# A change to a kernel

A Trainium2 kernel in raw Bass. Each change is traced through the code before it is run; then its result is given, and at the end why.

## The inputs

From the reference program:

~~~python
D_MODEL = 1024
BATCH = 1
SEQ = 256
DEPTH = 2
HEAD_DIM = 64
N_HEADS = D_MODEL // HEAD_DIM
SB_HEADS = N_HEADS // 4
DIL_HEADS = N_HEADS - SB_HEADS
DIL_PATTERNS = ((128, 1), (512, 4), (2048, 16))
DIL_GROUP_HEADS = DIL_HEADS // len(DIL_PATTERNS)
OUT_WIDTH = (SB_HEADS + DIL_GROUP_HEADS) * HEAD_DIM
BLOCK = 128
N_BUCKETS = 32
MAX_DISTANCE = 2048
D_FF = 2816
RWKV_HEAD = 64
RWKV_HEADS = D_MODEL // RWKV_HEAD
D_DECAY_LORA = 64
D_AAA_LORA = 64
D_GATE_LORA = 160
NORM_EPS = 1e-6
GN_EPS = 64e-5
NEG_INF = -1e30
N_EVEN = (DEPTH + 1) // 2
N_ODD = DEPTH // 2
GRID_W = 64
CTX_LEN = 256
Q_BLOCK = 128
ROPE_THETA = 10000.0
EPS = 1e-6
N_MOD = 6
N_BRANCH = 3
CONV_DIM = 512
CONV_WIDTH = 31
MLA_HEADS = 8
MLA_Q_RANK = 384
MLA_KV_RANK = 256
MLA_NOPE = 64
MLA_ROPE = 32
MLA_V = 64
MLA_QK = MLA_NOPE + MLA_ROPE
GQA_HEADS = 8
GQA_KV_HEADS = 2
GQA_HEAD_DIM = 64
GQA_GROUP = GQA_HEADS // GQA_KV_HEADS
FFN_CONV_WIDTH = 3
MLA_SCALE = MLA_QK ** -0.5
def setup_inputs(seed=0):
    out = dict(first_inputs(seed))
    for name, value in second_inputs(seed + 1).items():
        if name != "x":
            out[name + "_2"] = value
    return out
def setup_inputs(seed=0):
    import zlib
    import numpy as np
    out = dict(_drawn_inputs(seed))
    spreads = {}
    factors = {'attn_q_norm': 7.578,
     'attn_k_norm': 7.41,
     'rw_w1': 8.0,
     'rw_w2': 8.0,
     'rw_a1': 3.104,
     'rw_a2': 3.08,
     'rw_kk': 5.546,
     'rw_lnx_g': 2.925,
     'rw_lnx_b': 8.0,
     'ctx_2': 4.494,
     'b_mod_2': 5.698,
     'g_norm1_2': 8.0,
     'g_norm2_2': 3.517,
     'b_gate_2': 8.0,
     'conv_dw_b_2': 8.0,
     'conv_ln_g_2': 8.0,
     'conv_ln_b_2': 8.0,
     'g_q_a_2': 8.0,
     'w_q_b_2': 3.815,
     'g_kv_a_2': 8.0,
     'g_mla_q_2': 8.0,
     'g_mla_k_2': 8.0,
     'g_gqa_q_2': 8.0,
     'g_gqa_k_2': 8.0,
     'ffn_dw_b_2': 8.0}
    for name, (base, spread) in spreads.items():
        noise = np.random.default_rng([zlib.crc32(name.encode()), seed]).standard_normal(out[name].shape)
        drawn = base * np.exp(spread * noise) if base else spread * noise
        out[name] = __import__('jax').numpy.asarray(drawn.astype(out[name].dtype))
    for name, factor in factors.items():
        out[name] = (out[name] * factor).astype(out[name].dtype)
    return out
~~~

## The kernel

This version passes the check below. Parts that the changes do not touch are left out, as marked.

~~~python
from contextlib import ExitStack
import concourse.bass as bass
import concourse.mybir as mybir
import numpy as np
F32 = mybir.dt.float32
F32R = mybir.dt.float32r
BF16 = mybir.dt.bfloat16
ALU = mybir.AluOpType
ACT = mybir.ActivationFunctionType
AX_X = mybir.AxisListType.X
P = 128
D = 1024
KT = D // P
S = 256
NT = S // P
HD = 64
FF = 2816
FPAIRS = FF // 256
# ... lines 19 to 21 left out
SB_HEADS, DIL_HEADS, GROUP = 4, 12, 4
# ... lines 23 to 25 left out
CONV, TAPS = 512, 31
QR, KVR = 384, 256
MH, NOPE, ROPE, QK = 8, 64, 32, 96
GH, GKV = 8, 2
DEPTH = 2
ROPE_COLS = 2 * P + 4 * S
FTILES = 3 * FPAIRS
# ... lines 33 to 37 left out
RING = 3
# ... lines 39 to 61 left out
def dilated_valid(head, dist):
    group = head // GROUP
# ... lines 64 to 126 left out
STREAM_H_AT = 29440
# ... lines 128 to 159 left out
def build(nc, d, out, ffn_tiles, stream_tiles):
    tiles = d["weights"].shape[0]
    ctx = ExitStack()
    with ctx:
# ... lines 164 to 195 left out
        latent_parts = [parts("latent_high", 25088, 4, S), parts("latent_low", 26112, 4, S)]
        grouped_parts = [parts("grouped_high", 27264, 4, S), parts("grouped_low", 28288, 4, S)]
        conv_parts = [parts("conv_high", 20992, 4, S), parts("conv_low", 22016, 4, S)]
        branch_parts = [parts("branch_high", 27264, KT, S), parts("branch_low", STREAM_H_AT, KT, S)]
        ps = ctx.enter_context(nc.psum_tensor("ps", [P, 8, 512], F32))
# ... lines 201 to 203 left out
        def C(name, n=P):
            return const[:, CCOL[name]:CCOL[name] + n]
        def carve(at, *shape, parts=P):
            n = int(np.prod(shape))
            v = arena[0:parts, at:at + n]
            if len(shape) == 2:
                v = v.rearrange("p (a b) -> p a b", a=shape[0])
            if len(shape) == 3:
                v = v.rearrange("p (a b c) -> p a b c", a=shape[0], b=shape[1])
            return v
# ... lines 214 to 263 left out
        by_chunk = lambda v: v.rearrange("p m (c t) -> p (m c) t", c=NT)
# ... lines 265 to 267 left out
        T_first = [carve(16384 + 1024 * c, RW_HEADS, HD, parts=HD) for c in range(NT)]
        Tt = [carve(18432, RW_HEADS, P), spare[:, 0, :].rearrange("p (n t) -> p n t", n=RW_HEADS)]
        MATRICES = NT * RW_HEADS
# ... lines 271 to 299 left out
        rden = carve(10468, 2, 2)
        rope = carve(10472, ROPE_COLS)
        rot_m, rot_g = rope[0:QK, 0:QK], rope[:, P:2 * P]
        cos_m, sin_m, cos_g, sin_g = [rope[:, 2 * P + S * i:2 * P + S * (i + 1)] for i in range(4)]
        k_m = carve(11752, MH, 2 * S)
        k_g = carve(15848, 2 * S)
        v_m = carve(16360, 2 * NT, MH * HD)
        v_g = carve(18408, 2 * NT, P)
        gates = carve(18944, 24, S)
        q_m = carve(25088, MH, S)
        q_g = carve(27136, 4, S)
        qa = carve(28160, 3, S)
        kva = carve(28928, 2, S)
        branches = carve(5240, KT, S)
        glu = carve(2048, 4, S + TAPS - 1)
        glu_gate = carve(3192, 4, S)
        conv = carve(4216, 4, S)
        sq_g = carve(5240, 5, S)
        stds = carve(6520, 2, S)
# ... lines 319 to 327 stand in the diff
                   dict(i=2, x=cx, cond=1, layer=1, slot=0, rope=False, full=False, ready="c_ready", need=2),
                   dict(i=3, x=x[:], cond=0, layer=1, slot=S, rope=True, full=True, ready="x_ready", need=8)]
        NORMS = {0: 6, 1: 8, 2: 10, 3: 11}
        FULL = {0: 0, 1: 1, 3: 2}
        HEADS = MH + GH
        MM_STREAM, MM_KEYS = 43, 8
        mm_first = 8 + 27
# ... lines 335 to 346 left out
        mod_in = [sem(f"mod_loaded{i}") for i in range(2)]
        NAMES = """freed const_loaded x_loaded gate_scaled normed_high normed_low squares_added zero_set act_step dve_step pool_step
            sq_ready ss_ready std_ready h_ready x_ready gate_ready up_ready gate_used act_ready last_act down_done bank_done h_scaled
            mm_ready mm_evac proj_ready side_in bias_mm bias_row bias_out bias_ready flip_ready flip_used
            v_ready v_evac qk_sq qk_normed merged_high merged_low sb_z sb_abs sb_log sb_sp sb_neg sb_cum sb_arg sb_w sb_o merged_ready
            dl_s dl_max dl_e dl_p dl_t dl_pt dl_o out_done
            kept_h mix_ready rw_pow rw_decay rw_factor rw_factors rw_sq table_ss table_sqrt table_inverse table_spread rw_r_out rw_rk rw_side bonus_sum bonus_done
# ... lines 354 to 360 stand in the diff
        @block.sync
        def _(sp):
            sp.dma_start(x[:], d["x"].rearrange("p (k t) -> p k t", k=KT)).then_inc(s["x_loaded"], 16)
            sp.dma_start(vec[:], d["vec"]).then_inc(s["x_loaded"], 16)
            for t in range(2):
                sp.dma_start(ring[:, t, :], d["weights"][t]).then_inc(loaded[t], 16)
            sp.dma_start(const[:], d["const"]).then_inc(s["const_loaded"], 16)
            sp.dma_start(ring[:, 2, :], d["weights"][2]).then_inc(loaded[2], 16)
            def refill(first, count, sem, at, step):
                rounds = count // RING
                if rounds > 1:
                    with sp.Fori(0, rounds) as r:
                        for t in range(RING):
                            to = (first + t) % RING
                            sp.wait_ge(sem, at + step * t + r * (step * RING))
                            sp.dma_start(ring[:, to, :], d["weights"][bass.ds(first + RING + t + r * RING, 1)].rearrange("a p n -> (a p) n"))\
                              .then_inc(loaded[to], 16)
                for t in range(rounds * RING if rounds > 1 else 0, count):
                    to = (first + t) % RING
                    sp.wait_ge(sem, at + step * t)
                    sp.dma_start(ring[:, to, :], d["weights"][first + RING + t]).then_inc(loaded[to], 16)
# ... lines 382 to 385 left out
            def behind_halves(t):
                split = t["halves"]
                both = lambda tile: 2 * tile in split and 2 * tile + 1 in split
# ... lines 389 to 401 left out
                refill(t["tile"] + again, upto - again, s["half_low"], t["half"] + split.index(2 * again) + 2, 2)
# ... lines 403 to 417 left out
        def _(pool):
            nc.gpsimd.memset(zero_row[:], 0.0).then_inc(s["zero_set"], 1)
            def ffn(n):
                if n == 0:
                    pool.wait_ge(s["const_loaded"], 16)
                if n == MOD_FFNS - 1:
                    pool.wait_ge(s["y_ready"], 1)
                    pool.dma_start(cx.rearrange("p k t -> p (k t)"), d["ctx"]).then_inc(s["side_in"], 16)
                    pool.dma_start(rope, d["rope"]).then_inc(s["side_in"], 16)
                if n:
                    pool.wait_ge(s["x_ready"], (0, 2, 3, 5)[n] * QUARTERS)
                for c in range(2):
                    pool.dma_start(cond_row[c], d["cond"][:, c * D:(c + 1) * D].broadcast_to((P, D))).then_inc(s["cond_in"], 16)
# ... lines 431 to 477 left out
        def _(pe):
# ... lines 479 to 514 left out
            def ffn(n, h_need, ahead=None):
                base, t0, u0 = n * FPAIRS, ffn_tiles[n], n * FTILES
# ... lines 517 to 594 left out
                def down(t, i, buf, j, last=False):
                    pe.wait_ge(s["act_ready"], base + j + 1)
# ... lines 597 to 615 left out
                def pair(half, i, of):
                    t, j = 2 + 3 * half, 2 * i + half
                    bank = 2 * ((half + 1) % 2)
                    project(t, i, bank, of).then_inc(s["gate_ready"], 1)
                    if plain and half == 0 and isinstance(i, int):
                        pe.wait_ge(s["std_ready"], h_need)
                    project(t + 1, i, bank + 1, of).then_inc(s["up_ready"], 1)
# ... lines 623 to 726 left out
            def attention():
# ... lines 728 to 793 left out
                def scores(js):
                    for j in js:
                        if j >= 2:
                            pe.wait_ge(s["dl_pt"], j - 1)
                    for g in range(3):
                        for part in range(2):
                            for j in js:
                                at, r, hh = 1 + 3 * ((j + 1) % 2) + g, rows_of(j), GROUP * g + j
                                q, k = qk[r, 4 + hh // 2, :], qk[r, 10 + hh // 2, :]
                                if part == 0:
                                    pe.matmul(ps[:, at, 0:P], q[:, 0:P], k[:, 0:P], start=True, stop=True)
                                    continue
                                mm = pe.matmul(ps[:, at, P:SBW], q[:, P:S], k, start=True, stop=True)
                                if g == 2:
                                    mm.then_inc(s["dl_s"], 1)
# ... lines 809 to 1189 left out
            def latent_key_sums(t):
                pe.wait_ge(s["mk_sq"], t["i"] + 1)
# ... lines 1192 to 1194 left out
                mm.then_inc(s["mk_ss"], 1)
            def stream(t):
                i, full, slot = t["i"], t["full"], t["slot"]
                flat = lambda v: v.rearrange("p a b -> p (a b)")
# ... lines 1199 to 1224 left out
                if full:
                    def query_sums(at):
# ... lines 1227 to 1229 left out
                        elif at < 14:
                            b, tt = (at - 6) // 2, at % 2
                            to = 2 + 4 * b + tt
# ... lines 1233 to 1243 left out
                for p in range(MH // 4):
# ... lines 1245 to 1252 left out
                for k in range(2):
                    wv = w.take(4)
                    for tt in range(NT):
# ... lines 1256 to 1264 left out
                if full:
                    n = FULL[i]
                    pe.wait_ge(s["mq_sq"], n + 1)
                    def head_sums(at):
                        mm = pe.matmul(ps[:, 6, at:at + 1], halves_of(sq[0:QK, at // 2, :], at % 2), C("ones", 1)[0:QK], start=True, stop=True)
                        if at == 2 * MH - 1:
                            mm.then_inc(s["mq_ss"], 1)
                    split_one((0, 1), among=head_sums)
                    split_pairs(1)
                    pe.wait_ge(s["q_summed"], n + 1)
                latent_key_sums(t)
                gates_at()
                if t["rope"]:
                    r = 2 * t["layer"]
                    pe.wait_ge(s["mk_std"], i + 1)
                    for b in range(4):
                        mm = pe.matmul(ps[0:QK, 4 + b, :], rot_m, flat(q_m[0:QK, 2 * b:2 * b + 2, :]), start=True, stop=True)
                    mm.then_inc(s["rot_m_done"], 1)
                    gates_at()
                    pe.wait_ge(s["in_normed"], 2 * i + 2)
                    pe.wait_ge(s["rot_used"], r + 1)
                    for b in range(2):
                        pe.matmul(ps[:, 4 + b, :], rot_g, flat(q_g[:, 2 * b:2 * b + 2, :]), start=True, stop=True)
                    pe.matmul(ps[:, 6, 0:S], rot_g, k_g[:, slot:slot + S], start=True, stop=True).then_inc(s["rot_m_done"], 1)
                    gates_at()
                    pe.wait_ge(s["mk_normed"], i + 1)
                    pe.wait_ge(s["rot_used"], r + 2)
                    for b in range(4):
                        mm = pe.matmul(ps[0:QK, 4 + b, :], rot_m, k_m[0:QK, 2 * b:2 * b + 2, slot:slot + S], start=True, stop=True)
                    mm.then_inc(s["rot_m_done"], 1)
# ... lines 1295 to 1297 left out
                keys = slot + S
                base = HEADS * n
                def head(j):
                    if j < MH:
                        return q_m[0:QK, j, :], k_m[0:QK, j, 0:keys], j // 2, j % 2
                    b, half = (j - MH) // 2, (j - MH) % 2
                    r = slice(half * HD, (half + 1) * HD)
                    return q_g[r, b, :], k_g[r, 0:keys], b, half
                two_banks = lambda j: 2 * ((j + 2) % 3)
                def scores(j):
# ... lines 1308 to 1318 stand in the diff
                                              prob[:, j % 2, tt, c * P:(c + 1) * P], C("ident"))
                    mm.then_inc(s["at_t"], 1)
                def weigh(j, part):
                    pe.wait_ge(s["at_pt"], base + j + 2)
                    if j == MH // 2 and 0 in part:
                        pe.wait_ge(s["mm_evac"], mm_n[0])
                    if j == MH and 0 in part:
                        pe.wait_ge(s["part_high"], 8 * n + 1)
                    for c in part:
                        for i in (j, j + 1):
                            _, _, b, half = head(i)
                            o = ps[half * HD:(half + 1) * HD, 6 + b // 2, (b % 2) * S:(b % 2 + 1) * S]
                            v = v_m[:, c, i * HD:(i + 1) * HD] if i < MH else v_g[:, c, half * HD:(half + 1) * HD]
                            mm = pe.matmul(o, v, pT[i % 4][:, c, :], start=(c == 0), stop=(c == keys // P - 1), skip_group_check=True)
                            if c == keys // P - 1:
                                mm.then_inc(s["at_o"], 1)
                chunks = range(keys // P)
# ... lines 1336 to 1344 left out
                            mm_n[0] += 1
                pe.wait_ge(s["roped"], n + 1)
                scores(0)
                gate_blocks(0, 5)
                pe.wait_ge(s["mm_evac"], mm_n[0])
                scores(1)
                scores(2)
# ... lines 1352 to 1365 stand in the diff
                        for k in range(4):
                            mm = pe.matmul(ps[:, 4, 0:S], C("ones"), conv[:, k, :], start=(k == 0), stop=(k == 3))
                        mm.then_inc(s["glu_sum"], 1)
                    if behind == 2:
                        pe.wait_ge(s["glu_sq"], n + 1)
                        for k in range(4):
                            mm = pe.matmul(ps[:, 5, 0:S], C("ones"), sq[:, k, :], start=(k == 0), stop=(k == 3))
                        mm.then_inc(s["glu_ss"], 1)
                def branch(number, moving, behind=None):
                    pe.wait_ge(s["part_low"], 7 * n + number)
# ... lines 1376 to 1386 left out
                branch(1, latent_parts, behind=channel_sums)
                branch(2, grouped_parts)
# ... lines 1389 to 1397 left out
                pe.wait_ge(s["part_low"], 7 * n + 5)
# ... lines 1399 to 1403 left out
                for q in (2, 3):
                    pe.wait_ge(s["part_low"], 7 * n + 4 + q)
# ... lines 1406 to 1433 left out
        def _(actv):
# ... lines 1435 to 1445 left out
            def norm_root(n, bank, which):
                actv.wait_ge(s["ss_ready"], n + 1)
                a(std[:, which, 0:S], ps[:, bank, 0:S], ACT.Sqrt, bias=NORM_EPS, scale=1.0 / D).then_inc(s["std_ready"], 1)
# ... lines 1449 to 1461 left out
            def splitter(n):
                t0 = ffn_tiles[n]
                def high(t, i=0):
                    at, to = (t0 + t) % RING, (t0 + t) % 2
# ... lines 1466 to 1468 left out
                    for cols in (slice(0, TILE // 2), slice(TILE // 2, TILE)):
                        a(w_parts[:, to, 0, cols], ring[:, at, cols], ACT.Copy).then_inc(s["w_high"], 1)
# ... lines 1471 to 1474 left out
            def ffn(n, h_need, need, ahead=None):
                base = n * FPAIRS
# ... lines 1477 to 1493 left out
                def step(j, buf, i, t, tiles=3):
                    actv.wait_ge(s["gate_ready"], base + j + 1)
                    actv.wait_ge(s["act_ready"], base + j - 1)
# ... lines 1497 to 1524 left out
                if ahead:
                    actv.wait_ge(s["up_ready"], base + FPAIRS)
# ... lines 1527 to 1533 left out
            def high_halves(t, upto):
                while halves[0] < t["half"] + upto:
                    u = halves[0]
                    tile, half = divmod(t["halves"][u - t["half"]], 2)
                    tile += t["tile"]
                    actv.wait_ge(loaded[tile % RING], 16 * (tile // RING + 1))
                    if u >= 3:
                        actv.wait_ge(s["half_used"], u - 1)
                    a(half_parts[:, u % 3, 0, :], ring[:, tile % RING, half * HALF:(half + 1) * HALF], ACT.Copy).then_inc(s["half_high"], 1)
                    halves[0] += 1
            def attention():
# ... lines 1545 to 1548 left out
                def pair(p):
# ... lines 1550 to 1554 left out
                def root(i):
                    actv.wait_ge(s["table_ss"], i + 1)
                    a(qk_root[i], ps[0:ROOTS, 4, 0:S], ACT.Sqrt, bias=NORM_EPS, scale=1.0 / HD).then_inc(s["table_sqrt"], 1)
# ... lines 1558 to 1578 left out
                a(z_abs, ps[:, 4:8, 0:SBW], ACT.Abs, scale=SCALE).then_inc(s["sb_abs"], 1)
# ... lines 1580 to 1621 left out
            def rwkv(h_need):
# ... lines 1623 to 1638 left out
                def keys(p):
# ... lines 1640 to 1666 left out
                a(shrink, cum, ACT.Exp, scale=DECAY).then_inc(s["rw_decay"], 1)
# ... lines 1668 to 1773 left out
                a(head_root, ps[0:ROOTS, 4, 0:S], ACT.Sqrt, bias=GN_EPS, scale=1.0 / HD).then_inc(s["table_sqrt"], 1)
# ... lines 1775 to 1777 left out
            def conv_ffn(n, t):
                base, at = n * FPAIRS, (n - 4) * FPAIRS
                high, _ = splitter(n)
                def step(j, buf, i, t, first=False):
                    def side_out(side, need, done):
                        actv.wait_ge(s[need], base + j + 1)
# ... lines 1784 to 1790 left out
                    if not first:
                        actv.wait_ge(s["act_ready"], base + j - 1)
# ... lines 1793 to 1813 left out
                if ahead:
                    actv.wait_ge(s["up_ready"], base + FPAIRS)
# ... lines 1816 to 1820 left out
            def stream(t):
# ... lines 1822 to 1854 left out
                if i == 3:
                    actv.wait_ge(s["mk_normed"], 3)
# ... lines 1857 to 1859 left out
                a(v_g[:, slot // P:slot // P + NT, :], ps[:, mm_n[0] % 4, :].rearrange("p (m t) -> p m t", m=2)[:, :, 0:P], ACT.Copy)\
# ... lines 1861 to 1865 left out
                if full:
                    high_halves(t, 20)
                actv.wait_ge(s["in_ss"], i + 1)
                root = lambda dst, src, n: a(dst, src, ACT.Sqrt, bias=NORM_EPS, scale=1.0 / n)
                root(stds[:, 0, :], ps[:, 4, 0:S], KVR)
                root(stds[:, 1, :], ps[:, 7, 0:S], HD).then_inc(s["in_std"], 1)
                if not full:
                    high_halves(STREAMS[3], 1)
                    norm_root(NORMS[3], 5, 1)
                    high_halves(STREAMS[3], 2)
                if full:
                    evac(glu[:, 0:2, TAPS // 2:TAPS // 2 + S])
                    evac(glu[:, 2:4, TAPS // 2:TAPS // 2 + S])
                    for p in range(MH // 2):
                        evac(q_m[0:QK, 2 * p:2 * p + 2, :], rows=slice(0, QK), square=sq[0:QK, 2 * p:2 * p + 2, :],
                             squared="mq_sq" if p == MH // 2 - 1 else None, gain=V("g_mla_q", l)[0:QK])
                if full:
                    high_halves(t, 22)
                for p in range(MH // 4):
# ... lines 1885 to 1888 left out
                for tt in range(NT):
# ... lines 1890 to 1902 left out
                if full:
                    n = FULL[i]
                    high_halves(t, 24)
                    actv.wait_ge(s["mq_ss"], n + 1)
                actv.wait_ge(s["mm_evac"], mm_n[0])
                a(sq[0:QK], k_m[0:QK, :, slot:slot + S], ACT.Square).then_inc(s["mk_sq"], 1)
                if not full:
                    high_halves(STREAMS[3], 4)
                if full:
                    merge_gates(0, 2)
                    actv.wait_ge(s["q_summed"], n + 1)
                    a(q_scale, q_sum[:, 0:2 * HEADS], ACT.Sqrt)
                actv.wait_ge(s["in_normed"], 2 * i + 2)
                actv.wait_ge(s["mk_ss"], i + 1)
                root(std_flat, sums, QK).then_inc(s["mk_std"], 1)
                if full:
                    merge_gates(2, 9)
                    high_halves(t, 45)
                    actv.wait_ge(s["glu_gated"], n + 1)
                if not full:
# ... lines 1923 to 1936 stand in the diff
                    actv.wait_ge(s["at_t"], base + j + 1)
                    if j >= 4:
# ... lines 1939 to 1956 stand in the diff
                high_halves(t, 49)
                actv.wait_ge(s["glu_ss"], n + 1)
                root(std[:, 0, 0:S], ps[:, 5, 0:S], CONV).then_inc(s["glu_std"], 1)
                high_halves(t, 52)
                actv.wait_ge(s["glu_norm"], n + 1)
                for k in range(4):
                    link.mark(a(conv[:, k, :], conv[:, k, :], ACT.Silu, bias=V("conv_ln_b", 4 * l + k), scale=V("conv_ln_g", 4 * l + k)))
                link.wait()
                a(conv_parts[0][:], conv, ACT.Copy).then_inc(s["part_high"], 1)
                high_halves(t, 55)
                for p in range(4):
                    high_halves(t, min(56 + p, 58))
                    actv.wait_ge(s["branch_sum"], 4 * n + p + 1)
                    a(branch_parts[0][:, 2 * p:2 * p + 2, :], branches[:, 2 * p:2 * p + 2, :], ACT.Copy).then_inc(s["part_high"], 1)
                high_halves(t, 64)
# ... lines 1972 to 1979 left out
            high_halves(FIRST, 2)
# ... lines 1981 to 1993 left out
        def _(dve):
            link = Link(dve, s["dve_step"])
            tt, ts, stt = nc.vector.tensor_tensor, nc.vector.tensor_scalar, nc.vector.scalar_tensor_tensor
            def norm(n, src, gain):
                dve.wait_ge(s["std_ready"], n + 1)
                link(nc.vector.reciprocal(rstd[:, 0, 0:S], std[:, 0, 0:S]))
# ... lines 2000 to 2003 left out
            def splitter(n):
# ... lines 2005 to 2007 left out
                def low(t, i=0, halves=range(2)):
                    at, to = (t0 + t) % RING, (t0 + t) % 2
                    for half in halves:
                        cols = slice(half * TILE // 2, (half + 1) * TILE // 2)
                        dve.wait_ge(s["w_high"], 2 * (u0 + t) + half + 1 + 12 * i)
                        minus(w_parts[:, to, 1, cols], ring[:, at, cols], w_parts[:, to, 0, cols]).then_inc(s["w_low"], 1)
# ... lines 2014 to 2062 left out
            def ffn(n, h_need, then=None, ahead=None):
                base = n * FPAIRS
# ... lines 2065 to 2084 left out
                def scale_gate(j):
                    dve.wait_ge(s["gate_ready"], base + j + 1)
                    tt(halves_of(silu_g[:, j, :]), halves_of(ps[:, 2 * j, :]), inverse, ALU.mult).then_inc(s["gate_scaled"], 1)
                def scaled_activation(j):
                    dve.wait_ge(s["gate_used"], base + j + 1)
                    link(tt(halves_of(silu_g[:, j, :]), halves_of(silu_g[:, j, :]), inverse, ALU.mult))
                    dve.wait_ge(s["up_ready"], base + j + 1)
                    activation(j, j, silu_g[:, j, :], ps[:, 2 * j + 1, :], True)
                def step(j, buf, i, t, mod=False):
# ... lines 2094 to 2096 left out
                    dve.wait_ge(s["gate_used"], base + j + 1)
                    dve.wait_ge(s["up_ready"], base + j + 1)
# ... lines 2099 to 2154 left out
                for b in range(4):
# ... lines 2156 to 2159 left out
                    else:
                        dve.wait_ge(s["down_done"], base + FPAIRS)
# ... lines 2162 to 2190 left out
            def attention():
# ... lines 2192 to 2194 left out
                flat = lambda v: v.rearrange("p a b -> p (a b)")
# ... lines 2196 to 2210 left out
                def logits(j):
# ... lines 2212 to 2220 left out
                    ts(m, m, -1.0, None, ALU.mult).then_inc(s["dl_max"], 1)
                def shares(j):
                    L = logit[:, j % 2]
                    dve.wait_ge(s["dl_e"], j + 1)
                    link(nc.vector.reciprocal(den[:, j % 2], den[:, j % 2]))
                    ts(L[:, :, 0:P], L[:, :, 0:P], den[:, j % 2, 0:1], None, ALU.mult)
                    ts(L[:, :, P:SBW], L[:, :, P:SBW], den[:, j % 2, 1:2], None, ALU.mult).then_inc(s["dl_p"], 1)
# ... lines 2228 to 2282 left out
            def rwkv(mm0):
                flat = lambda v: v.rearrange("p a b -> p (a b)")
                wide = lambda name: C(name).unsqueeze(1).broadcast_to((P, 4, P))
                rows = [slice(0, HD), slice(HD, P)]
                pair = lambda v, p: flat(v[:, 2 * p:2 * p + 2, :])
# ... lines 2288 to 2336 left out
                tt(cum, cum, mid.unsqueeze(2).broadcast_to((P, 2 * KT, P + 1)), ALU.subtract).then_inc(s["rw_pow"], 1)
# ... lines 2338 to 2450 left out
                for p in range(4):
                    dve.wait_ge(s["gn_sum"], p + 1)
                    stt(out=pair(y, p), in0=ps[:, 4 + p, :], scalar=-1.0 / HD, in1=pair(y, p), op0=ALU.mult, op1=ALU.add).then_inc(s["gn_mean"], 1)
# ... lines 2454 to 2461 left out
                for p in range(4):
# ... lines 2463 to 2469 left out
                    tt(pair(y, p), pair(y, p), pair(rw_bonus, p), ALU.add).then_inc(s["y_ready"], 1)
# ... lines 2471 to 2487 left out
            def conv_ffn(n, t):
                base, at, l = n * FPAIRS, (n - 4) * FPAIRS, t["layer"]
# ... lines 2490 to 2494 left out
                def step(j, buf, i, t, first=False):
# ... lines 2496 to 2509 left out
                    dve.wait_ge(s["gate_used"], base + j + 1)
# ... lines 2511 to 2538 left out
                def last_step():
# ... lines 2540 to 2546 left out
                    dve.wait_ge(s["gate_used"], base + j + 1)
# ... lines 2548 to 2551 left out
                    for r in range(2):
# ... lines 2553 to 2559 left out
                        if r == 0:
                            dve.wait_ge(s["down_done"], base + j - 1)
# ... lines 2562 to 2568 left out
                for m in range(KT):
                    if m == KT - 2:
                        dve.wait_ge(s["down_done"], base + FPAIRS)
# ... lines 2572 to 2584 left out
            def open_ahead(t):
# ... lines 2586 to 2588 left out
                for q in range(QUARTERS):
                    ks = slice(2 * q, 2 * q + 2)
                    tt(h[:, ks, :], scaled_x[:, ks, :], rstd[:, 1:2, 0:S].broadcast_to((P, 2, S)), ALU.mult).then_inc(s["h_scaled"], 1)
                shifted_low(t["layer"], t["cond"], 0, stream_high, stream_low, "stream_h_high", t["i"] + 1, "stream_h_low")
                lows(t, 2)
            def stream(t, mm):
                i, full, slot, l = t["i"], t["full"], t["slot"], t["layer"]
                flat = lambda v: v.rearrange("p a b -> p (a b)")
# ... lines 2597 to 2606 left out
                scale = lambda v, g, r: stt(out=v, in0=v, scalar=g, in1=r, op0=ALU.mult, op1=ALU.mult)
# ... lines 2608 to 2614 left out
                scale(key, V("g_gqa_k", l), stds[:, 1, :]).then_inc(s["in_normed"], 1)
                qf, kf = flat(q_m[0:QK]), k_m[0:QK, :, slot:slot + S]
                def depthwise_conv(blocks, taps=range(TAPS)):
                    for tap in taps:
                        for b in blocks:
                            wt, src = V("conv_w", (TAPS * l + tap) * 4 + b), glu[:, b, tap:tap + S]
                            if tap == 0:
                                link.mark(ts(conv[:, b, :], src, wt, V("conv_b", 4 * l + b), ALU.mult, ALU.add))
                                continue
                            dve.wait_ge(link.sem, link.n - len(blocks) + 1 + (blocks.index(b) if tap == TAPS - 1 else 0))
                            ins = stt(out=conv[:, b, :], in0=src, scalar=wt, in1=conv[:, b, :], op0=ALU.mult, op1=ALU.add)
                            if tap == TAPS - 1:
                                ins.then_inc(s["glu_in"], 1)
                            else:
                                link.mark(ins)
                if full:
# ... lines 2631 to 2638 left out
                    depthwise_conv((0, 1, 2), range(18, 19))
                    dve.wait_ge(s["mq_ss"], n + 1)
                    by_head = lambda v: v.rearrange("p (j t) -> p j t", t=NT)
                    tt(by_head(q_sum[:, 0:2 * MH]), by_head(ps[:, 6, 0:2 * MH]), rank.unsqueeze(1).broadcast_to((P, MH, NT)), ALU.add)\
                        .then_inc(s["q_summed"], 1)
                    for tap in range(19, 23):
                        lows(t, tap + 4)
                        depthwise_conv((0, 1, 2), range(tap, tap + 1))
                if not full:
                    lows(STREAMS[i + 1], 4)
                dve.wait_ge(s["mk_std"], i + 1)
                def key_reciprocals(heads):
                    for j in heads:
                        link.mark(nc.vector.reciprocal(std_m[0:QK, j, :], std_m[0:QK, j, :]))
# ... lines 2653 to 2656 left out
                def scale_keys():
                    link.wait()
                    scale(kf, V("g_mla_k", l)[0:QK], std_m[0:QK]).then_inc(s["mk_normed"], 1)
                if full:
                    link.mark(nc.vector.reciprocal(q_scale, q_scale))
                if not t["rope"]:
                    key_reciprocals(range(MH))
# ... lines 2664 to 2666 left out
                    for tap in range(23, TAPS):
                        depthwise_conv((0, 1, 2), range(tap, tap + 1))
                        lows(t, tap + 12)
                else:
                    over = lambda v, parts, n: v[0:parts].unsqueeze(1).broadcast_to((parts, n, S))
                    fold = lambda v: v.rearrange("p b (m t) -> p (b m) t", m=2)
                    key_reciprocals(range(4))
                    dve.wait_ge(s["rot_m_done"], 3 * l + 1)
                    tt(sq[0:QK], fold(ps[0:QK, 4:8, :]), over(sin_m, QK, MH), ALU.mult).then_inc(s["rot_used"], 1)
                    key_reciprocals(range(4, MH))
                    scale_keys()
                    lows(t, 35)
                    link(tt(q_m[0:QK], q_m[0:QK], over(cos_m, QK, MH), ALU.mult))
                    lows(t, 36)
                    dve.wait_ge(s["rot_m_done"], 3 * l + 2)
                    link.mark(tt(sq_g[:, 0:4, :], fold(ps[:, 4:6, :]), over(sin_g, P, 4), ALU.mult))
                    tt(sq_g[:, 4, :], ps[:, 6, 0:S], sin_g, ALU.mult).then_inc(s["rot_used"], 1)
                    lows(t, 37)
                    dve.wait_ge(s["rot_used"], 2 * l + 1)
                    link(tt(qf, qf, flat(sq[0:QK]), ALU.add))
# ... lines 2687 to 2690 left out
                    dve.wait_ge(s["rot_m_done"], 3 * l + 3)
                    link.mark(tt(sq[0:QK], fold(ps[0:QK, 4:8, :]), over(sin_m, QK, MH), ALU.mult))
                    lows(t, 40)
                    dve.wait_ge(s["mk_normed"], i + 1)
                    link(tt(kf, kf, over(cos_m, QK, MH), ALU.mult))
                    lows(t, 41)
                    dve.wait_ge(s["rot_used"], 2 * l + 2)
                    tt(flat(q_g), flat(q_g), flat(sq_g[:, 0:4, :]), ALU.add)
                    tt(key, key, sq_g[:, 4, :], ALU.add)
                    lows(t, 42)
                    tt(kf, kf, sq[0:QK], ALU.add)
                nc.vector.memset(rden, 0.0).then_inc(s["roped"], 1)
                lows(t, 44)
# ... lines 2704 to 2710 stand in the diff
                def low_part(number, into, whole, ms=slice(0, 4)):
# ... lines 2712 to 2741 stand in the diff
                    link.mark(stt(out=conv[:, b, :], in0=ps[:, 4, 0:S], scalar=-1.0 / CONV, in1=conv[:, b, :], op0=ALU.mult, op1=ALU.add))
# ... lines 2743 to 2749 stand in the diff
                        at = mm + 31 + 4 * at_b + p
                        dve.wait_ge(s["mm_ready"], at + 1)
                        g, o = flat(gates[:, 8 * b + 2 * p:8 * b + 2 * p + 2, :]), flat(branches[:, 2 * p:2 * p + 2, :])
                        if at_b == 0:
                            tt(o, ps[:, at % 4, :], g, ALU.mult).then_inc(s["mm_evac"], 1)
                        else:
                            tt(g, ps[:, at % 4, :], g, ALU.mult).then_inc(s["mm_evac"], 1)
# ... lines 2757 to 2762 left out
                        if at_b == 2 and p:
                            low_part(3 + p, branch_parts, branches, pair_of(p - 1))
                        if at_b == 1 and p == 1:
                            low_part(3, conv_parts, conv)
                        if at_b == 0 and p == 3:
                            dve.wait_ge(s["glu_std"], n + 1)
                            link(nc.vector.reciprocal(rstd[:, 0, 0:S], std[:, 0, 0:S]))
                            tt(conv, conv, rstd[:, 0, 0:S].unsqueeze(1).broadcast_to((P, 4, S)), ALU.mult).then_inc(s["glu_norm"], 1)
                        if at_b < 2 or p < 3:
                            lows(t, 48 + 4 * at_b + p)
                low_part(7, branch_parts, branches, pair_of(3))
                nc.vector.memset(rden, 0.0).then_inc(s["merged_ready"], 1)
# ... lines 2775 to 2811 left out
def stream_blocks(a, l, full):
    cuts, at = {}, 0
    for name, width in (("value", CONV), ("gate", CONV), ("qa", QR), ("kva", KVR), ("kr", ROPE), ("gq", GH * HD), ("gk", GKV * HD),
# ... lines 2815 to 2822 left out
    keys = [blocks_of(kv_b[:, :, :NOPE].reshape(KVR, -1)), blocks_of(kv_b[:, :, NOPE:].reshape(KVR, -1), "k")]
# ... lines 2824 to 2905 left out
~~~

## The check

Each version is built for the chip and then run in the instruction-level simulator with its race detector on. The run must end, and the outputs must be finite and agree with the reference within bounds. A version can fail by a data race, a semaphore race, a deadlock, NaN or inf, wrong values, a read of memory that it has not written, or a refusal by the build. The simulator fills memory that was never written with NaN and refuses most reads of bytes that still belong to an earlier tile.

## Change 1, to the kernel above

~~~diff
--- before.py
+++ after.py
@@ -319,9 +319,11 @@
         q_sum = carve(8312, 2 * (MH + GH) + 2)
         q_scale = carve(8312 + 2 * (MH + GH) + 2, 2 * (MH + GH))
         std_m = carve(6264, MH, S)
+        den_of = carve(8312, MH + GH, NT)
         prob = carve(5240, 2, 2, 512)
         pT = [carve(7288, 2 * NT, S), glu_gate, carve(0, 2 * NT, S), carve(1024, 2 * NT, S)]
-        latent_sum = carve(STREAM_H_AT, 4, S)
+        weighed = carve(STREAM_H_AT, 4, S)
+        shared = weighed.rearrange("p b s -> p (b s)").rearrange("p (t i d) -> p t i d", t=NT, i=MH)
         attended = ps[:, 6:8, :].rearrange("p b (m t) -> p (b m) t", m=2)
         STREAMS = [dict(i=0, x=cx, cond=1, layer=0, slot=0, rope=False, full=True, ready="c_ready", need=0),
                    dict(i=1, x=x[:], cond=0, layer=0, slot=S, rope=True, full=True, ready="x_ready", need=6),
@@ -354,7 +356,7 @@
             bonus_biased rw_turned rw_v_turned rwA rwA_copied rwA_masked rw_ab diag_kept small_done small_zero small_spread top_B top_Bs top_C top_T rw_x rw_xs rw_u rw_us rw_y rw_s rw_ys rw_ys2 rw_s0
             gn_sum gn_mean gn_sq bonus_gated y_ready
             c_ready cond_in cond_ready mod_used mod_done w_high w_low h_high h_low half_high half_low half_used stream_h_high stream_h_low up_used conv_done silu_ready in_sq in_ss in_std in_normed glu_gated glu_in glu_sum glu_sq glu_ss glu_std glu_norm part_high part_low branch_sum
-            mq_sq mq_ss q_summed mk_sq mk_ss mk_std mk_normed rot_m_done rot_used roped at_s at_max at_e at_p at_t at_pt at_o""".split()
+            mq_sq mq_ss q_summed mk_sq mk_ss mk_std mk_normed rot_m_done rot_used roped at_s at_max at_e at_norm at_t at_pt at_o""".split()
         sems = {n: sem(n) for n in NAMES}
         s = sems
         block = ctx.enter_context(nc.Block())
@@ -1308,11 +1310,21 @@
                     q, k, _, _ = head(j)
                     if j >= 3:
                         pe.wait_ge(s["at_pt"], base + j - 2)
+                    if j == MH + 3:
+                        pe.wait_ge(s["at_norm"], 5 * n + 2)
                     for tt in range(NT):
                         mm = pe.matmul(ps[:, two_banks(j) + tt, 0:keys], q[:, tt * P:(tt + 1) * P], k, start=True, stop=True)
                     mm.then_inc(s["at_s"], 1)
+                def shares(group, pair):
+                    pe.wait_ge(s["at_norm"], 5 * n + 2 * group + 1)
+                    pe.wait_ge(s["at_pt"], base + (MH + 1, HEADS - 2)[group])
+                    for tt in range(NT):
+                        for b in range(4):
+                            to = (b % 2) * S + tt * P
+                            mm = pe.transpose(ps[:, pair + b // 2, to:to + P], flat(shared[:, tt, 2 * b:2 * b + 2, :]), C("ident"))
+                    mm.then_inc(s["at_s"], 1)
                 def turn(j):
-                    pe.wait_ge(s["at_p"], base + j + 1)
+                    pe.wait_ge(s["at_e"], base + j + 1)
                     for c in range(keys // P):
                         for tt in range(NT):
                             mm = pe.transpose(ps[:, two_banks(j) + c // 2, (c % 2) * S + tt * P:(c % 2) * S + (tt + 1) * P],
@@ -1352,14 +1364,18 @@
                 gate_blocks(5, 10)
                 for j in range(HEADS):
                     turn(j)
+                    if j and j + 2 < HEADS:
+                        scores(j + 2)
                     first = j - j % 2 - 2
                     if first >= 0:
                         weigh(first, parts_of[j % 2])
                     else:
                         gate_blocks(10 + 3 * j, 13 + 3 * j)
-                    if j + 3 < HEADS:
-                        scores(j + 3)
+                    if j == MH:
+                        shares(0, two_banks(j))
+                shares(1, two_banks(HEADS))
                 weigh(HEADS - 2, chunks)
+                pe.wait_ge(s["at_norm"], 5 * n + 4)
                 def channel_sums(behind):
                     if behind == 0:
                         pe.wait_ge(s["glu_in"], 4 * (n + 1))
@@ -1923,14 +1939,19 @@
                     return
                 keys, base = slot + S, HEADS * n
                 two_banks = lambda j: 2 * ((j + 2) % 3)
+                def spread_shares(group, pair):
+                    actv.wait_ge(s["at_s"], 18 * n + (12, 18)[group])
+                    a(weighed, ps[:, pair:pair + 2, :].rearrange("p b (m t) -> p (b m) t", m=2), ACT.Copy).then_inc(s["at_norm"], 1)
                 def exponentials(j):
                     actv.wait_ge(s["at_max"], base + j + 1)
                     if j >= 2:
                         actv.wait_ge(s["at_t"], base + j - 1)
                     for tt in range(NT):
                         ins = a(prob[:, j % 2, tt, 0:keys], ps[:, two_banks(j) + tt, 0:keys], ACT.Exp, bias=nmax[:, j % 4, tt:tt + 1],
-                                scale=q_scale[:, 2 * j + tt:2 * j + tt + 1], accum_out=rden[:, j % 2, tt:tt + 1])
+                                scale=q_scale[:, 2 * j + tt:2 * j + tt + 1], accum_out=den_of[:, j, tt:tt + 1])
                     ins.then_inc(s["at_e"], 1)
+                    if j == MH + 2:
+                        spread_shares(0, two_banks(MH))
                 exponentials(0)
                 exponentials(1)
                 for j in range(HEADS):
@@ -1939,18 +1960,18 @@
                         actv.wait_ge(s["at_o"], base + j - 3)
                     a(pT[j % 4][:, 0:keys // P, :], ps[:, two_banks(j):two_banks(j) + keys // S, :].rearrange("p b (c t) -> p (b c) t", c=2), ACT.Copy)\
                         .then_inc(s["at_pt"], 1)
-                    if j == MH + 1:
-                        actv.wait_ge(s["at_o"], base + MH)
-                        a(latent_sum, attended, ACT.Copy).then_inc(s["part_high"], 1)
                     if j == MH + 3:
                         actv.wait_ge(s["part_high"], 8 * n + 1)
-                        a(latent_parts[0][:], latent_sum, ACT.Copy).then_inc(s["part_high"], 1)
+                        a(latent_parts[0][:], weighed, ACT.Copy).then_inc(s["part_high"], 1)
                     if j + 2 < HEADS:
                         exponentials(j + 2)
                     if j == 1:
                         keep_last_gates()
-                actv.wait_ge(s["at_o"], base + HEADS)
-                a(grouped_parts[0][:], attended, ACT.Copy).then_inc(s["part_high"], 1)
+                actv.wait_ge(s["part_low"], 7 * n + 1)
+                spread_shares(1, two_banks(HEADS))
+                high_halves(t, 47)
+                actv.wait_ge(s["at_norm"], 5 * n + 5)
+                a(grouped_parts[0][:], weighed, ACT.Copy).then_inc(s["part_high"], 1)
                 high_halves(t, 48)
                 actv.wait_ge(s["mm_evac"], t["mm"] + 31)
                 a(gates[:, 22:24, :], gates[:, 22:24, :], ACT.Sigmoid)
@@ -2704,7 +2725,7 @@
                 keys, base = slot + S, HEADS * n
                 two_banks = lambda j: 2 * ((j + 2) % 3)
                 def row_max(j):
-                    dve.wait_ge(s["at_s"], base + j + 1)
+                    dve.wait_ge(s["at_s"], 18 * n + j + (j >= MH + 3) + 1)
                     m = nmax[:, j % 4, :]
                     link(nc.vector.tensor_reduce(m, ps[:, two_banks(j):two_banks(j) + 2, 0:keys], AX_X, ALU.max))
                     stt(out=m, in0=m, scalar=-1.0, in1=q_scale[:, 2 * j:2 * j + 2], op0=ALU.mult, op1=ALU.mult).then_inc(s["at_max"], 1)
@@ -2712,30 +2733,40 @@
                     dve.wait_ge(s["part_high"], 8 * n + 1 + number)
                     stt(out=into[1][:, ms, :], in0=whole[:, ms, :], scalar=1.0, in1=into[0][:, ms, :], op0=ALU.mult, op1=ALU.subtract)\
                         .then_inc(s["part_low"], 1)
+                def inverse_sums(group):
+                    dve.wait_ge(s["at_e"], base + MH * group + MH)
+                    of = den_of[:, MH * group:MH * group + MH, :]
+                    link(nc.vector.reciprocal(of, of))
+                    nc.vector.tensor_copy(shared, of.rearrange("p i t -> p t i").unsqueeze(3).broadcast_to((P, NT, MH, HD))).then_inc(s["at_norm"], 1)
+                def weighed_heads(group):
+                    dve.wait_ge(s["at_o"], base + MH * group + MH)
+                    dve.wait_ge(s["at_norm"], 5 * n + 2 * group + 2)
+                    tt(weighed, attended, weighed, ALU.mult).then_inc(s[("part_high", "at_norm")[group]], 1)
                 depthwise_conv((3,), range(4))
                 row_max(0)
                 lows(t, 45)
                 row_max(1)
                 for j in range(HEADS):
-                    dve.wait_ge(s["at_e"], base + j + 1)
-                    link(nc.vector.reciprocal(rden[:, j % 2, :], rden[:, j % 2, :]))
-                    for q in range(NT):
-                        ins = ts(prob[:, j % 2, q, 0:keys], prob[:, j % 2, q, 0:keys], rden[:, j % 2, q:q + 1], None, ALU.mult)
-                    ins.then_inc(s["at_p"], 1)
                     if j + 2 < HEADS:
                         row_max(j + 2)
                     if j == 3:
                         lows(t, 46)
+                    if j == MH - 1:
+                        inverse_sums(0)
+                    if j == MH + 1:
+                        weighed_heads(0)
+                    if j == HEADS - 2:
+                        low_part(1, latent_parts, weighed)
                     if t["rope"] and j < MH:
                         depthwise_conv((0, 1, 2), range(23 + j, 24 + j))
                         if j != 3:
                             depthwise_conv((3,), range(4 + j - (j > 3), 5 + j - (j > 3)))
                     elif t["rope"] and j < HEADS - 3:
-                        depthwise_conv((3,), range(11 + 3 * (j - MH), 14 + 3 * (j - MH)))
-                    elif not t["rope"] and j != 3 and j < HEADS - 3:
-                        depthwise_conv((3,), range(4 + 2 * (j - (j > 3)), 6 + 2 * (j - (j > 3))))
-                low_part(1, latent_parts, latent_sum)
-                depthwise_conv((3,), range(26 if t["rope"] else 28, TAPS))
+                        depthwise_conv((3,), range(11 + 4 * (j - MH), 15 + 4 * (j - MH)))
+                    elif not t["rope"] and j != 3 and j < HEADS - 2:
+                        depthwise_conv((3,), range(4 + 2 * (j - (j > 3)), TAPS if j == HEADS - 3 else 6 + 2 * (j - (j > 3))))
+                inverse_sums(1)
+                weighed_heads(1)
                 lows(t, 47)
                 dve.wait_ge(s["glu_sum"], n + 1)
                 for b in range(4):
@@ -2743,7 +2774,7 @@
                 link.wait()
                 tt(flat(sq[:, 0:4, :]), flat(conv), flat(conv), ALU.mult).then_inc(s["glu_sq"], 1)
                 lows(t, 48)
-                low_part(2, grouped_parts, attended)
+                low_part(2, grouped_parts, weighed)
                 pair_of = lambda p: slice(2 * p, 2 * p + 2)
                 for at_b, b in enumerate((1, 2, 0)):
                     for p in range(4):
~~~

### Trace

**Step 1. Hunks in order.**
1. `den_of` [P,16,2] goes at arena 8312. `weighed`, with its view `shared` [P,2,8,64], replaces `latent_sum` at 29440.
2. Semaphore `at_p` is replaced by `at_norm`.
3. PE: `scores(j)` gains an `at_norm` wait at j=11, `shares` is new, and `turn` waits `at_e`.
4. PE loop: `scores(j+2)` comes before `weigh`. Shares are transposed at j=8 and after the loop, with a closing `at_norm` wait.
5. ACT: `spread_shares` is new, and sums go to `den_of`.
6. ACT: the `latent_sum` copy and two `at_o` waits go; the tail is reordered.
7. DVE: `row_max` has a new `at_s` count.
8. DVE: per-head scaling is removed. `inverse_sums` and `weighed_heads` are new, conv taps are redistributed, and `low_part(1)` moves.
9. DVE: `low_part(2)` reads `weighed`.

**Step 2. `at_s` counts.** HEADS = 8 + 8 = 16. PE issues scores 0..2, then scores(3) at j=1, up to scores(15) at j=13. At j=8, scores(10) makes 11 and `shares(0)` makes 12. Scores(11) makes 13, scores(15) makes 17 and `shares(1)` makes 18. `row_max(10)` waits 18n+11, `row_max(11)` waits 18n+13, and `spread_shares` waits 12 and 18. All agree, and PE completes matmuls in order.

**Step 3. `at_norm` counts, with several engines incrementing.** Could a wait be met by the wrong increment? The chain is: inverse 0 (DVE, 1); PE waits 1, then spread 0 (ACT, 2, behind `at_s` 12). `weighed_heads(0)` waits 2 and increments `part_high`. Inverse 1 follows it on DVE (3), PE waits 3, spread 1 gives 4, and `weighed_heads(1)` waits 4 and gives 5. Every increment is behind the previous one, so five per stream is exact. `part_high` likewise: DVE 1, ACT latent 2 after waiting 1, ACT grouped 3 after `at_norm` 5. `low_part` waits 2 and 3.

**Step 4. PSUM score banks.** `two_banks(j)` is 4, 0, 2 for j = 0, 1, 2. Scores(j+2) takes the banks of head j-1 and waits `at_pt` base+j, the copy of head j-1. For j=1 that is scores(3) in bank 4 after copy(0). `turn(j)` overwrites scores after `at_e` base+j+1; that exp itself waited `at_max`, so both readers are done. `shares(0)` uses banks 2,3, which were head 8's; `at_pt` base+9 covers copy(8). The next user, scores(11), waits `at_norm` 5n+2, after ACT's read. `shares(1)` uses `two_banks(16)` = 0, last head 13, and `at_pt` base+14 covers it. Later projections into low banks wait `at_norm` 5n+4. Each bank handover has a wait.

**Step 5. Waits lost with the DVE block.** DVE no longer waits `at_e` per head. Can `row_max(j+2)` overwrite `nmax[:, (j+2)%4]` while exp(j-2) reads it? `row_max(4)` waits scores(4), which waits `at_pt` 2; copy(1) waited `at_t` 2, and turn(1) waited `at_e` 2, so exp(0) is finished. At j+2=15: scores(15) waits `at_pt` 13, copy(12) follows turn(12), which follows `at_e` 13, past exp(11). The chain holds. The `prob` slot is still guarded by `at_t` base+j-1.

**Step 6. `den_of` over `q_sum`.** `den_of` spans 8312..8344; `q_sum` spans 8312..8346; `q_scale` starts at 8346. The printed last reader of `q_sum` is ACT's `a(q_scale, q_sum[:, 0:2 * HEADS], ACT.Sqrt)`. Moreover, `row_max(0)` needs the reciprocal of `q_scale`, and exp(0) waits for it. `pT[0]` ends at 7288+1024 = 8312, clear. Does `accum_out` add to old contents? The old code reused `rden[:, j % 2]` holding a reciprocal, with no clear per head, so it must overwrite. Group 0 is read after `at_e` base+8, group 1 after base+16. All 32 sums are written before their first read.

**Step 7. `weighed` lifetime.** Its first write moves from ACT j=9 to DVE j=7. Could PE still read the stream's normalized input at 29440? The last `gate_blocks(13,16)` is at PE j=1. `at_e` base+8 means exp(7), which waited `at_t` base+6, so turn(5) and everything earlier on PE finished. Afterwards: PE reads `shared`, spread 0 overwrites behind `at_s` 12, and DVE multiplies behind `at_norm` 2. ACT copies behind `part_high` 1, `low_part(1)` reads behind `part_high` 2, and inverse 1 writes later on DVE. Spread 1 waits `part_low` 7n+1 and `at_s` 18. Branch parts at 29440 come after `low_part(2)`, which waits ACT's grouped copy.

**Step 8. Values and legality.** A transpose for `tt`, `b` turns [query, (head, d)] into rows half·64+d at column (b%2)·256+tt·128. The spread flattens two banks to block b. `attended` uses rows half·64 and bank 6+b//2, the same layout, and grouped heads follow it with j-MH = 2b+half. Unnormalized exponentials are at most about 1 after the maximum, so sums stay near 512 or less. `weighed_heads` has one PSUM and one SBUF input. The broadcast copy has three free dimensions. Transposes are arena data with the identity that `turn` uses. `flat` is defined in PE `stream` for three dimensions.

**Step 9. Could it hang?** At PE j=8, `shares(0)` needs copy(8), which needs `at_o` 5; weigh(4) at j=7 gave 6. Inverse 0 waits for exp(7), and on DVE it stands behind `row_max(9)`, whose scores(9) is issued before `shares(0)`. Spread 0 sits after exp(10), needing `row_max(10)` from scores(10), already issued before `shares(0)`. At j=9 scores(11) gets `at_norm` 2; then weigh(6) finishes `at_o` 8, `weighed_heads(0)` runs, and weigh(8) at j=10 gets `part_high` 1. At the end, inverse 1 needs exp(15) and `low_part(1)`, whose ACT copy is at j=11. `high_halves(t, 47)` comes before the `at_norm` 5 wait, but DVE reaches `weighed_heads(1)` before `lows(t, 47)`, and PE passes on `at_norm` 4 alone. The bodies of `gate_blocks` and `keep_last_gates` are left out; scores(3) still precedes `gate_blocks(13,16)`, so ACT can reach j=1's end as before. No cycle appears.

**Step 10. Conv taps.** With rope, block 3 gets 0..3, then 4..10 over seven heads, then 11..14, 15..18, 19..22, 23..26, 27..30 at j=8..12. Without rope, 4,5 at j=0 through 26,27 at j=12, and 28..30 at j=13. Every tap occurs once. For blocks 0..2 the wait `link.n - len(blocks) + 1` stays safe: each later j has `row_max`'s linked reduction, and marks only add. `glu_in` still reaches 4 per stream, and DVE waits `glu_sum` before rereading `conv`.

**Step 11. Weighing.** No fault was followed to a failure. The riskiest new access is the early reuse of 29440 by `inverse_sums(0)`, closed by `dve.wait_ge(s["at_e"], base + MH * group + MH)` through turn(5). Next is `nmax` without its old wait, closed through `at_s` and `at_pt`. Remaining doubt lies in omitted lines that might use these names or bytes. The forecast is a pass.

Verdict before the run: it passes the check (chance of passing: 86 in 100).

### Result

The version passed the check. It also gave the right result on a Trainium2 chip.

## Why change 1 passed

A near version failed with a data race:

~~~text
PsumBankConflict: PSUM bank conflict (core 0): PE WRITE(ps) and the earlier Activation READ(ps) both use PSUM bank 0, partitions 0-31, and nothing orders them: the earlier instruction is Activation instruction #801 and engine PE is only synchronized with Activation instructions through #800.
Prior Instruction I-15307 : ACT Activation wait:S[at_s]>=18 out=[dt.float32@arena_set+29440:[[31488, 128], [1, 1024]]] in=[dt.float32@ps_set:[[4096, 128], [1, 1024]], 0, 1, 0] func=ActivationFunctionType.Copy  update:S[at_norm]++1
[cut]
~~~

From that version to this one:

~~~diff
--- before.py
+++ after.py
@@ -1376,4 +1376,5 @@
                 shares(1, two_banks(HEADS))
                 weigh(HEADS - 2, chunks)
+                pe.wait_ge(s["at_norm"], 5 * n + 4)
                 def channel_sums(behind):
                     if behind == 0:
@@ -1967,7 +1968,7 @@
                     if j == 1:
                         keep_last_gates()
-                high_halves(t, 47)
                 actv.wait_ge(s["part_low"], 7 * n + 1)
                 spread_shares(1, two_banks(HEADS))
+                high_halves(t, 47)
                 actv.wait_ge(s["at_norm"], 5 * n + 5)
                 a(grouped_parts[0][:], weighed, ACT.Copy).then_inc(s["part_high"], 1)
@@ -2766,6 +2767,6 @@
                         depthwise_conv((3,), range(4 + 2 * (j - (j > 3)), TAPS if j == HEADS - 3 else 6 + 2 * (j - (j > 3))))
                 inverse_sums(1)
+                weighed_heads(1)
                 lows(t, 47)
-                weighed_heads(1)
                 dve.wait_ge(s["glu_sum"], n + 1)
                 for b in range(4):
~~~

The place most easily broken is the reuse of PSUM banks 0 and 1 after the attention loop. `shares(1, two_banks(HEADS))` transposes into banks 0 and 1, since `two_banks(16)` is 0, and ACT's `spread_shares(1, ...)` reads them after `at_s` reaches 18. Later PE work returns to those banks. `pe.wait_ge(s["at_norm"], 5 * n + 4)`, placed after the last `weigh`, keeps PE behind that read: the fourth `at_norm` increment of a stream is the one attached to the spread copy.

The near version lacked that wait. Its message names the pair: a PE write and an ACT read of bank 0, where the read waits `at_s` 18, writes arena 29440 and increments `at_norm`. For n=0 that is the copy in `spread_shares(1, ...)`. PE was synchronized only through ACT #800, one instruction short of #801. The rule is the message's, and the Trainium skill's PSUM page agrees: two engines on one bank and quadrant at once collide.

The near version also ordered `high_halves(t, 47)` before the spread and `lows(t, 47)` before `weighed_heads(1)`. The message reports only that nothing orders the two accesses, and the added wait supplies that order directly; what the wait alone or the reordering alone does was not run.

The trace in hindsight. The forecast was right. Step 4 decided it with "Later projections into low banks wait `at_norm` 5n+4", the line the near version lacked; step 3's count makes the fourth increment the second spread. Step 11 ranked the reuse of 29440 as riskiest, but the run of the near version shows the exposed spot was bank 0.
Step 8 is false in "`weighed_heads` has one PSUM and one SBUF input" only if `attended` were elsewhere; it is `ps[:, 6:8, :]`, so the step stands.
Step 9 rested on left-out bodies of `gate_blocks` and `keep_last_gates`; the pass settles that no deadlock arose there, and step 11's doubt about omitted users of the new bytes.

To carry over. When a change adds a last PSUM round trip before another phase, check that the engine writing those banks next waits for the final read, directly or through a chain of waits, and count which increment that wait needs.
